# A change to a kernel

A Trainium2 kernel in Tile. Each change is traced through the code before it is run; then its result is given, and at the end why.

## The inputs

From the reference program:

~~~python
D_MODEL = 2048
BATCH = 1
SEQ = 256
DEPTH = 1
CHUNK = 64
PLE_DIM = 256
EPS = 1e-6
ATT_HEAD_DIM = 64
ATT_WIDTH = D_MODEL // 2
ATT_HEADS = ATT_WIDTH // ATT_HEAD_DIM
BAND_CHUNKS = 9
MAX_REL_DIST = 256
GLA_HEADS = 4
GLA_WIDTH = D_MODEL // 2
GLA_DV = GLA_WIDTH // GLA_HEADS
GLA_KEY_WIDTH = GLA_WIDTH // 2
GLA_DK = GLA_KEY_WIDTH // GLA_HEADS
GLA_GATE_RANK = 16
GLA_GATE_TAU = 16.0
MIX_WIDTH = ATT_WIDTH + GLA_WIDTH
IN_SPLITS = (ATT_WIDTH, ATT_WIDTH, ATT_WIDTH,
             GLA_KEY_WIDTH, GLA_KEY_WIDTH,
             GLA_WIDTH, GLA_WIDTH,
             GLA_GATE_RANK)
IN_PROJ_WIDTH = sum(IN_SPLITS)
D_FF = 5632
CONV_WIDTH = 3
HEAD_DIM = 128
ATTN_HEADS = 8
RET_HEADS = 8
ATTN_WIDTH = ATTN_HEADS * HEAD_DIM
RET_WIDTH = RET_HEADS * HEAD_DIM
MIX_WIDTH_2 = ATTN_WIDTH + RET_WIDTH
IN_COLS = 3 * ATTN_WIDTH + 4 * RET_WIDTH
D_FF_2 = -(-(8 * D_MODEL) // (3 * 256)) * 256
MOBA_BLOCK = 256
MOBA_TOPK = 3
MOBA_Q_CHUNK = 32
RET_CHUNK = 128
RMS_EPS = 1e-6
def setup_inputs(seed=0):
    out = dict(first_inputs(seed))
    for name, value in second_inputs(seed + 1).items():
        if name != "x":
            out[name + "_2"] = value
    return out
def setup_inputs(seed=0):
    import zlib
    import numpy as np
    out = dict(_drawn_inputs(seed))
    spreads = {}
    factors = {'b_ffn_conv': 3.295,
     'norm_ple_w': 5.771,
     'q_norm_2': 8.0,
     'k_norm_2': 8.0,
     'g_ret_2': 2.937,
     'g_ple_2': 22.1,
     'b_ple_gate_2': 200.0}
    for name, (base, spread) in spreads.items():
        noise = np.random.default_rng([zlib.crc32(name.encode()), seed]).standard_normal(out[name].shape)
        drawn = base * np.exp(spread * noise) if base else spread * noise
        out[name] = __import__('jax').numpy.asarray(drawn.astype(out[name].dtype))
    for name, factor in factors.items():
        out[name] = (out[name] * factor).astype(out[name].dtype)
    return out
~~~

## The kernel

This version passes the check below. Parts that the changes do not touch are left out, as marked.

~~~python
import numpy as np
import concourse.bass as bass
from concourse import mybir
F32 = mybir.dt.float32
F32R = mybir.dt.float32r
I32 = mybir.dt.int32
AF = mybir.ActivationFunctionType
ALU = mybir.AluOpType
PSUM = bass.MemoryType.PSUM
P = 128
T = 256
D = 2048
KT = D // P
FF = 5632
EPS = 1e-6
FMIN = float(np.finfo(np.float32).min)
NEG = -1e30
HALVES = ((0, 24), (24, 44))
def weight_plan():
    tiles = []
    def gemm(kts, chunks):
        for ch in chunks:
            for k in range(kts[0], kts[1], 2):
                tiles.append((k, ch))
    def cols(name, bounds):
        return [[(name, a, b)] for a, b in bounds]
    def even(name, lo, hi, step=512):
        return cols(name, [(c, c + step) for c in range(lo, hi, step)])
# ... lines 29 to 51 left out
def plan_offsets(tiles):
    out, off = [], 0
    for k, ch in tiles:
        w = sum(b - a for _, a, b in ch)
        out.append((off, w))
        off += P * 2 * w
    return out, off
VEC = [
# ... lines 60 to 64 left out
VOFF = {}
_o = 0
for _n, _w in VEC:
    VOFF[_n] = _o
    _o += _w
NV = _o
class Net:
    LOADS = 5
    AHEAD = 2
    def __init__(self, nc, tc, pools, ins, out):
        self.nc, self.tc = nc, tc
        self.sp, self.wp, self.ps = pools
        self.ins, self.out = ins, out
        self.plan = weight_plan()
        self.offs, _ = plan_offsets(self.plan)
        self.i = 0
        self.raw, self.H, self.L = {}, {}, {}
        self.ev, self.side = [], []
        self.done = set()
        self.nacc = 0
        self.forced = []
    def t(self, tag, shape, dt=F32, bufs=1, name=None):
        return self.sp.tile(shape, dt, tag=tag, name=name or tag, bufs=bufs)
    def psum(self, tag, bufs):
        return self.ps.tile([P, 512], F32, tag=tag, name=tag, bufs=bufs)
    def acc(self):
        return self.psum("acc", 4)
    def sc(self):
        return self.psum("sc", 2)
    def tr(self):
        return self.psum("tr", 1)
    def pv(self):
        return self.psum("pv", 1)
    def load(self, i):
        if i >= len(self.plan):
            return
        off, w = self.offs[i]
        r = self.wp.tile([P, 1024], F32, tag="raw", name="raw", bufs=5)
        self.nc.sync.dma_start(
            r[:, : 2 * w], self.ins["weights"][off : off + P * 2 * w].rearrange("(p f) -> p f", p=P))
        self.raw[i] = r
    def split(self, i):
        if i >= len(self.plan):
            return
        w2 = 2 * self.offs[i][1]
        r = self.raw.pop(i)
        h = self.wp.tile([P, 1024], F32R, tag="wh", name="wh", bufs=3)
        l = self.wp.tile([P, 1024], F32R, tag="wl", name="wl", bufs=3)
        self.nc.scalar.activation(h[:, :w2], r[:, :w2], AF.Copy)
        self.nc.vector.tensor_sub(l[:, :w2], r[:, :w2], h[:, :w2].bitcast(F32))
        self.H[i], self.L[i] = h, l
    def prime(self, n0, n1):
        for i in range(n0, n1):
            self.load(i)
    def slot(self):
        i = self.i
        self.i += 1
        self.load(i + self.LOADS)
        self.split(i + self.AHEAD)
        self.tick()
        return self.H.pop(i), self.L.pop(i), self.offs[i][1]
    def step(self, q, j=0):
        g = q[j]
        try:
            next(g)
        except StopIteration:
            q.remove(g)
    def tick(self):
        if self.ev:
            self.step(self.ev)
        if self.side:
            self.step(self.side)
    def need(self, key):
        n = 0
        while key not in self.done:
            n += 1
            assert n < 10000 and (self.ev or self.side), key
            self.tick()
        if n:
            self.forced.append((self.i, key, n))
    def wait(self, key):
        while key not in self.done:
            yield
    def begin_chunk(self):
        c = self.nacc
        self.nacc += 1
        if c >= 2:
            self.need(("acc", c - 2))
        return c, [self.acc(), self.acc()]
    def mm(self, out, lhsT, rhs, start, stop, **kw):
        self.nc.tensor.matmul(out, lhsT, rhs, start=start, stop=stop, skip_group_check=True, **kw)
    def prod_b(self, acts, acc, width=512):
# ... lines 157 to 172 left out
    def prod_a(self, acts, acc, width=512):
# ... lines 174 to 190 left out
    def chunk(self, kind, acts, evict, width=512):
        c, acc = self.begin_chunk()
        (self.prod_a if kind == "A" else self.prod_b)(acts, acc, width)
        def run():
            yield from evict(acc)
            self.done.add(("acc", c))
        self.ev.append(run())
    def v2(self, ap):
        return ap.rearrange("p (b t) -> p b t", b=2)
    def bc2(self, ap):
        return ap.unsqueeze(1).broadcast_to([P, 2, ap.shape[-1]])
    def col(self, name, j):
        o = VOFF[name] + j
        return self.vec[:, o : o + 1]
    def rsqrt(self, y, m, n):
        nc = self.nc
        sh = self.t("nsh", [P, 16], I32, bufs=2)[:, :n]
        tt = self.t("nt", [P, 16], F32, bufs=2)[:, :n]
        nc.vector.tensor_single_scalar(sh, m.bitcast(I32), 1, ALU.logical_shift_right)
        nc.vector.tensor_scalar(y.bitcast(I32), sh, -1.0, float(0x5F3759DF), ALU.mult, ALU.add)
        nc.vector.tensor_scalar(m, m, -0.5, None, ALU.mult)
        for _ in range(3):
            nc.vector.tensor_mul(tt, y, y)
            nc.vector.tensor_mul(tt, tt, m)
            nc.vector.scalar_tensor_tensor(y, tt, 1.5, y, ALU.add, ALU.mult)
    def hilo(self, R, j, src, scale):
        nc = self.nc
        hi, lo = R[:, j, 0, :], R[:, j, 1, :]
        nc.scalar.activation(hi, src, AF.Copy, scale=scale)
        nc.vector.scalar_tensor_tensor(lo, src, scale, hi.bitcast(F32), ALU.mult, ALU.subtract)
    def square_sum(self, src, sq, first):
        nc = self.nc
        if first:
            nc.scalar.activation(sq, src, AF.Square)
        else:
            s = self.t("tq", [P, 512], bufs=2)
            s = self.v2(s)
            nc.scalar.activation(s, src, AF.Square)
            nc.vector.tensor_add(sq, sq, s)
    def new_sq(self, tag="sq"):
        return self.v2(self.t(tag, [P, 512], bufs=1))
    def region(self, n, name):
        return self.t(f"R{n}", [P, 8, 2, T], F32R, name=name)
    def acts_of(self, regions, n, key):
        return [(regions[k // 8][:, k % 8, 0, :], regions[k // 8][:, k % 8, 1, :], (key, k)) for k in range(n)]
    def col_sums(self, sq):
        nc = self.nc
        s = self.t("ty", [P, 512], bufs=3)[:, :T]
        nc.vector.tensor_add(s, sq[:, 0, :], sq[:, 1, :])
        ss = self.pv()
        for t in range(2):
            self.mm(ss[:, t * P : t * P + P], s[:, t * P : t * P + P], self.ones, True, True)
        return ss[:, 0 : 2 * P : P]
    def spread(self, colv, dst):
        b = self.pv()
        for t in range(2):
            self.mm(b[:, t * P : t * P + P], colv[:, t : t + 1].broadcast_to([P, P]), self.ident, True, True)
        self.nc.scalar.activation(dst, b[:, :T], AF.Copy)
    def row_scale(self, sq, key):
        nc = self.nc
        rc = self.t("rc", [P, 2], bufs=3)
        rb = self.t("rb", [P, T], bufs=3)
        def run():
            ss = self.col_sums(sq)
            m = self.t("nm", [P, 16], bufs=2)[:, :2]
            nc.vector.tensor_scalar(m, ss, 1.0 / D, EPS, ALU.mult, ALU.add)
            self.rsqrt(rc, m, 2)
            yield
            self.spread(rc, rb)
            self.done.add(key)
            yield
        return rc, rb, run()
    def consts(self):
        nc, ins = self.nc, self.ins
        self.vec = self.t("vec", [P, NV])
        nc.scalar.dma_start(self.vec, ins["vec"])
        self.X = self.t("X", [P, KT, T])
        self.ident = self.t("ident", [P, P])
        self.ones = self.t("ones", [P, P])
        nc.gpsimd.memset(self.ones, 1.0)
    def late_consts(self):
        nc, ins = self.nc, self.ins
        nc.scalar.dma_start(self.ident, ins["ident"])
        self.gmask = self.t("gmask", [P, P], I32)
        nc.scalar.dma_start(self.gmask, ins["gmask"])
        self.up16 = self.t("up16", [16, 512])
        nc.scalar.dma_start(self.up16, ins["up16"])
    def build(self):
        nc = self.nc
        self.consts()
        R = [self.region(0, "h0a"), self.region(1, "h0b")]
        sq = self.new_sq()
        for q in range(8):
            nc.sync.dma_start(self.X[:, 2 * q : 2 * q + 2, :], self.ins["xT"][:, 2 * q : 2 * q + 2, :])
            if q < self.LOADS:
                self.load(q)
            if q == 1:
                self.late_consts()
        def first(q):
            for k in (2 * q, 2 * q + 1):
                self.hilo(R[k // 8], k % 8, self.X[:, k, :], self.col("norm_mix_w", k))
                self.done.add(("h", k))
        first(0)
        self.split(0)
        first(1)
        self.split(1)
        def rest():
            for q in range(2, 8):
                first(q)
                if q % 2:
                    yield
            for q in range(8):
                self.square_sum(self.X[:, 2 * q : 2 * q + 2, :], sq, q == 0)
                if q % 4 == 3:
                    yield
            yield from rs
            self.done.add("h_end")
        self.rc, self.rb, rs = self.row_scale(sq, "rs1")
        self.ev.append(rest())
        self.mix1(self.acts_of(R, KT, "h"))
        self.ffn(1)
        self.ple(1)
        self.mix2()
        self.ffn(2)
        self.ple(2)
        assert self.i == len(self.plan)
        while self.ev or self.side:
            self.tick()
    def mix1(self, acts):
        nc = self.nc
        rc, rb = self.rc, self.rb
# ... lines 322 to 324 left out
        vg = self.t("S8b", [P, 2, 1024], name="vg")
        R4 = self.t("R4", [P, 4, 4, T], name="gla")
        gq, gk, ga, gz = (R4[:, i] for i in range(4))
        glr = self.t("glr", [P, 2, 16])
        def scaled_b(dst, scale):
            def ev(acc):
                yield from self.wait("rs1")
                for b in range(2):
                    nc.vector.scalar_tensor_tensor(
                        dst[:, 2 * b : 2 * b + 2, :], self.v2(acc[b]), scale, self.bc2(rb), ALU.mult, ALU.mult)
                    yield
            return ev
        def scaled_a(dst, c0, w, key=None, extra=None):
            def ev(acc):
                yield from self.wait("rs1")
                for t in range(2):
                    nc.scalar.activation(dst[:, t, c0 : c0 + w], acc[t][:, :w], AF.Copy, scale=rc[:, t : t + 1])
                    if extra is not None:
                        nc.vector.tensor_scalar(extra[:, t, :], acc[t][:, w : w + 16], rc[:, t : t + 1], None, ALU.mult)
                    yield
                if key:
                    self.done.add(key)
            return ev
# ... lines 348 to 356 left out
        def start():
            yield from self.wait("va")
            yield from side
            self.done.add("att1")
        self.side.append(start())
        self.chunk("B", acts, scaled_b(gq, 128 ** -0.5))
        def evk(acc):
            yield from scaled_b(gk, 1.0)(acc)
            self.done.add("gk")
        self.chunk("B", acts, evk)
        self.chunk("A", acts, scaled_a(vg, 0, 512))
        self.chunk("A", acts, scaled_a(vg, 512, 512, "vg"))
        st = {}
        self.side.append(self.gla(gq, gk, ga, gz, glr, vg, st))
        def evr(c):
            def ev(acc):
                yield from self.wait(("go", 3))
                rg = ga.rearrange("p a t -> p (a t)").rearrange("p (a t) -> p a t", a=2)
                for t in range(2):
                    nc.scalar.activation(rg[:, t, :], acc[t], AF.Silu, scale=rc[:, t : t + 1])
                yield
                o, rs = st["o"], st["rs"]
                for h in range(2):
                    for t in range(2):
                        hh = 2 * c + h
                        seg = o[:, t, hh * 256 : hh * 256 + 256]
                        nc.vector.scalar_tensor_tensor(
                            seg, seg, rs[:, hh * 2 + t : hh * 2 + t + 1], rg[:, t, h * 256 : h * 256 + 256], ALU.mult, ALU.mult)
                yield
                if c == 0:
                    yield from self.wait("att1")
                    st["Y1"] = self.region(3, "y1b")
                for h in range(2):
                    hh = 2 * c + h
                    pt = self.sc()
                    for b in range(2):
                        for t in range(2):
                            nc.tensor.transpose(pt[:, b * T + t * P : b * T + t * P + P],
                                                o[:, t, hh * 256 + b * P : hh * 256 + b * P + P], self.ident)
                    for b in range(2):
                        self.hilo(st["Y1"], 2 * hh + b, pt[:, b * T : b * T + T], self.col("gla_norm_w", b))
                        self.done.add(("y", 8 + 2 * hh + b))
                    yield
# ... lines 400 to 403 left out
        c, acc = self.begin_chunk()
# ... lines 405 to 407 left out
    def out_proj(self, acts, c0, acc0, r0, regs, wname, key):
        R = [self.region(r, f"{key}{r}") for r in regs]
        sq = self.new_sq()
        self.hR, self.hkey = R, key
        self.rc, self.rb, rs = self.row_scale(sq, (key, "rs"))
        for c in range(4):
            if c == 0:
                n, acc = c0, acc0
            else:
                n, acc = self.begin_chunk()
            self.prod_b(acts, acc)
            self.ev.append(self.ev_resid(n, acc, c, R, sq, wname, key, rs))
    def ev_resid(self, n, acc, c, R, sq, wname, key, rs):
        nc = self.nc
        for q in range(2):
            k0 = 4 * c + 2 * q
            x = self.X[:, k0 : k0 + 2, :]
            nc.vector.tensor_add(x, x, self.v2(acc[q]))
            if q == 1:
                self.done.add(("acc", n))
            for k in (k0, k0 + 1):
                self.hilo(R[k // 8], k % 8, self.X[:, k, :], self.col(wname, k))
                self.done.add((key, k))
            self.square_sum(x, sq, k0 == 0)
            yield
        if c == 3:
            yield from rs
    def att1(self, qT, kT, va, Y0):
        nc = self.nc
        bias, Pm, PT, st = {}, {}, {}, {}
        def fetch(g):
            if g < 8:
                b = self.t("aB", [P, 2, T], bufs=2)
                nc.sync.dma_start(b, self.ins["bias"][:, 2 * g : 2 * g + 2, :])
                nc.gpsimd.memset(b[0:64, :, 192:256], FMIN)
                bias[g] = b
        def scores(h):
            if h % 2 == 0:
                fetch(h // 2 + 1)
            b = bias[h // 2][:, h % 2, :]
            hp, blk = slice((h % 2) * 64, (h % 2) * 64 + 64), h // 2
            s = self.sc()
            self.mm(s[:, 0:128], qT[hp, blk, 0:128], kT[hp, blk, 0:128], True, True)
            self.mm(s[:, 128:384], qT[hp, blk, 128:256], kT[hp, blk, :], True, True)
            self.softmax(h, s, [b[:, 128:256], b], FMIN, Pm)
        for g in range(1):
            fetch(g)
        for s in range(18):
# ... lines 456 to 467 left out
            yield
    def softmax(self, h, s, masks, floor, Pm, scale=(None, None)):
        nc = self.nc
        p = self.t("aP", [P, 384], bufs=2)
# ... lines 472 to 487 left out
    def turn(self, h, Pm, PT):
        nc = self.nc
        p = Pm.pop(h)
        t = self.tr()
        for i in range(3):
            nc.tensor.transpose(t[:, i * P : i * P + P], p[:, i * P : i * P + P], self.ident)
        o = self.t("aT", [P, 384], bufs=2)
        nc.scalar.activation(o, t[:, :384], AF.Copy)
        PT[h] = o
    def values(self, h, PT, v, out, cols):
        p = PT.pop(h)
        self.mm(out[:, 0:T], v[:, 0, cols], p[:, 0:256], True, False)
        self.mm(out[:, P:T], v[:, 1, cols], p[:, 256:384], False, True)
    def hilo_plain(self, R, j, src):
        nc = self.nc
        nc.scalar.activation(R[:, j, 0, :], src, AF.Copy)
        nc.vector.tensor_sub(R[:, j, 1, :], src, R[:, j, 0, :].bitcast(F32))
    def gla(self, gq, gk, ga, gz, glr, vg, st):
        nc = self.nc
        flat = lambda a: a.rearrange("p a t -> p (a t)")
        zf, af, qf, kf = flat(gz), flat(ga), flat(gq), flat(gk)
        reset = self.t("g4", [P, 1024], name="greset")
        nc.gpsimd.memset(reset, 1.0)
        nc.gpsimd.memset(reset.rearrange("p (c t) -> p c t", t=64)[:, :, 0:1], 0.0)
        pt = self.tr()
        for t in range(2):
            nc.tensor.transpose(pt[0:16, t * P : t * P + P], glr[:, t, :], self.ident)
        glT = self.t("glT", [16, T])
        nc.scalar.activation(glT, pt[0:16, :T], AF.Copy)
        yield
        for g in range(2):
            z = self.sc()
            for b in range(2):
                j = 2 * g + b
                self.mm(z[:, b * T : b * T + T], self.up16[:, j * P : j * P + P], glT, True, True)
                nc.vector.tensor_scalar(gz[:, j, :], z[:, b * T : b * T + T], self.col("b_gla_gate", j), None, ALU.add)
        yield
        nc.scalar.activation(af, zf, AF.Abs)
        nc.scalar.activation(af, af, AF.Exp, scale=-1.0)
        yield
        nc.scalar.activation(af, af, AF.Ln, bias=1.0)
        nc.vector.scalar_tensor_tensor(zf, zf, 0.0, af, ALU.min, ALU.subtract)
        yield
        nc.vector.tensor_tensor_scan(af, reset, zf, 0.0, ALU.mult, ALU.add)
        yield
        ge = self.t("g4", [P, 1024], name="ge")
        dec = self.t("gdec", [P, 16])
        ch = lambda a: a.rearrange("p (c t) -> p c t", t=64)
        nc.scalar.activation(ge, af, AF.Exp, scale=1.0 / 16)
        yield from self.wait("gk")
        nc.vector.tensor_mul(qf, qf, ge)
        nc.vector.tensor_copy(dec.unsqueeze(2), ch(ge)[:, :, 63:64])
        yield
        nc.vector.tensor_sub(ch(zf), ch(af)[:, :, 63:64].broadcast_to([P, 16, 64]), ch(af))
        nc.scalar.activation(ge, af, AF.Exp, scale=-1.0 / 16)
        nc.scalar.activation(zf, zf, AF.Exp, scale=1.0 / 16)
        yield
        nc.vector.tensor_mul(ge, ge, kf)
# ... lines 546 to 548 left out
        kinv = ge.rearrange("p (a t) -> p a t", a=4)
        yield from self.wait("vg")
        o = self.t("S8a", [P, 2, 1024], name="go")
        ss = self.t("gss", [P, 8])
        rs = self.t("grs", [P, 8])
        st["o"], st["rs"] = o, rs
        for h in range(4):
            hs = slice(h * 256, h * 256 + 256)
            am = self.t("gAm", [P, 2, P], bufs=2)
            nc.gpsimd.memset(am, 0.0)
            kt = self.tr()
            at = self.sc()
            for t in range(2):
                ts = slice(t * P, t * P + P)
                nc.tensor.transpose(kt[:, ts], gz[:, h, ts], self.ident)
                self.mm(at[:, ts], kinv[:, h, ts], gq[:, h, ts], True, True)
            ke = self.t("gke", [P, T], bufs=1)
            nc.scalar.activation(ke, kt[:, :T], AF.Copy)
            nc.vector.copy_predicated(am, self.bc2(self.gmask), self.v2(at[:, :T]))
            yield
            u0, u1 = self.sc(), self.tr()
            S = self.t("gS", [P, 3, T])
            for c in range(3):
                r = slice((c % 2) * 64, (c % 2) * 64 + 64)
                u = u1[:, :T] if c == 2 else u0[:, c * T : c * T + T]
                self.mm(u, ke[r, (c // 2) * P : (c // 2) * P + P], vg[r, c // 2, hs], True, True)
                if c == 0:
                    nc.vector.tensor_copy(S[:, 0, :], u)
                else:
                    nc.vector.scalar_tensor_tensor(S[:, c, :], S[:, c - 1, :], dec[:, 4 * h + c : 4 * h + c + 1], u, ALU.mult, ALU.add)
            yield
            po = self.sc()
            for t in range(2):
                ot = po[:, t * T : t * T + T]
                self.mm(ot, am[:, t, :], vg[:, t, hs], t == 0, False)
                for c in (2 * t, 2 * t + 1):
                    if c == 0:
                        continue
                    r = slice((c % 2) * 64, (c % 2) * 64 + 64)
                    self.mm(ot[r], gq[:, h, c * 64 : c * 64 + 64], S[:, c - 1, :], False, True)
                sq = self.t("tq", [P, 512], bufs=2)
                nc.scalar.activation(sq[:, :T], ot, AF.Square, accum_out=ss[:, 2 * h + t : 2 * h + t + 1])
                nc.vector.tensor_copy(o[:, t, hs], ot)
            yield
        m = self.t("nm", [P, 16], bufs=2)[:, :8]
        nc.vector.tensor_scalar(m, ss, 1.0 / 256, EPS, ALU.mult, ALU.add)
        self.rsqrt(rs, m, 8)
        self.done.add(("go", 3))
        yield
    def ffn(self, blk):
        nc = self.nc
        hk = self.hkey
        acts = self.acts_of(self.hR, KT, hk)
        regs = (2, 3, 4) if blk == 1 else (0, 1, 4)
        hn = (0, 1) if blk == 1 else (2, 3)
        rb, rskey = self.rb, (hk, "rs")
        key = f"p{blk}"
        for half, (a, b) in enumerate(HALVES):
            G = [self.region(r, f"g{blk}{half}{r}") for r in regs]
            gk = f"g{blk}{half}"
            for c in range(a // 2, b // 2):
                ev = self.ev_glu1 if blk == 1 else self.ev_glu2
                self.chunk("B", acts, ev(c, c - a // 2, G, gk, rb, rskey))
            gacts = self.acts_of(G, b - a, gk)
            if half:
                R = [self.region(r, f"hp{r}") for r in hn]
# ... lines 615 to 624 left out
    def ev_add(self, n, acc, c):
        for q in range(2):
            x = self.X[:, 4 * c + 2 * q : 4 * c + 2 * q + 2, :]
            self.nc.vector.tensor_add(x, x, self.v2(acc[q]))
            yield
        self.done.add(("acc", n))
    def put_g(self, G, gk, j, src):
        nc = self.nc
        R = G[j // 8]
        hi, lo = R[:, j % 8 : j % 8 + 2, 0, :], R[:, j % 8 : j % 8 + 2, 1, :]
        nc.scalar.activation(hi, src, AF.Copy)
        nc.vector.tensor_sub(lo, src, hi.bitcast(F32))
        self.done.add((gk, j))
        self.done.add((gk, j + 1))
    def ev_glu1(self, c, cl, G, gk, rb, rskey):
        nc = self.nc
        def ev(acc):
            yield from self.wait(rskey)
            ys = []
            for q in range(2):
                u = self.t("tU", [P, 2, T + 2], bufs=2)
                nc.gpsimd.memset(u[:, :, 0:2], 0.0)
                nc.vector.tensor_mul(u[:, :, 2 : T + 2], self.v2(acc[q]), self.bc2(rb))
                yield
                y = self.v2(self.t("ty", [P, 512], bufs=3))
                for b in range(2):
                    j = q * 44 + 2 * c + b
                    nc.scalar.activation(y[:, b, :], u[:, b, 0:T], AF.Identity, scale=self.col("cw0", j), bias=self.col("b_ffn_conv", j))
                    nc.vector.scalar_tensor_tensor(y[:, b, :], u[:, b, 1 : T + 1], self.col("cw1", j), y[:, b, :], ALU.mult, ALU.add)
                    nc.vector.scalar_tensor_tensor(y[:, b, :], u[:, b, 2 : T + 2], self.col("cw2", j), y[:, b, :], ALU.mult, ALU.add)
                ys.append(y)
                yield
            nc.scalar.activation(ys[0], ys[0], AF.Gelu_apprx_tanh)
            nc.vector.tensor_mul(ys[1], ys[0], ys[1])
            self.put_g(G, gk, 2 * cl, ys[1])
            yield
        return ev
    def ev_glu2(self, c, cl, G, gk, rb, rskey):
        nc = self.nc
        def ev(acc):
            yield from self.wait(rskey)
            g = self.v2(self.t("ty", [P, 512], bufs=3))
            nc.vector.tensor_mul(g, self.v2(acc[0]), self.bc2(rb))
            s = self.v2(self.t("ty", [P, 512], bufs=3))
            nc.vector.tensor_mul(s, self.v2(acc[1]), self.bc2(rb))
            yield
            nc.scalar.activation(g, g, AF.Silu)
            nc.vector.tensor_mul(s, s, g)
            yield
            self.put_g(G, gk, 2 * cl, s)
            yield
        return ev
    def ple(self, blk):
# ... lines 678 to 680 left out
        rb, rskey = self.rb, (hk, "rs")
# ... lines 682 to 692 left out
        for c in range(4):
# ... lines 694 to 696 left out
            def gate(acc=acc, sig=sig, c=c):
                yield from self.wait(rskey)
                for q in range(2):
                    s = self.v2(self.t("ty", [P, 512], bufs=3))
                    nc.vector.tensor_mul(s, self.v2(acc[q]), self.bc2(rb))
                    if blk == 1:
                        nc.scalar.activation(s, s, AF.Sigmoid)
                    else:
                        for b in range(2):
                            nc.scalar.activation(s[:, b, :], s[:, b, :], AF.Sigmoid, bias=self.col("b_ple_gate_2", 4 * c + 2 * q + b))
                    sig.append(s)
# ... lines 708 to 710 left out
            def both(acc=acc, sig=sig, c=c, pj=pj, n=n, gate=gate):
                yield from gate()
                self.done.add(("acc", n))
                yield
                yield from self.wait(("pj", blk, c))
                yield from self.ev_ple(blk, c, pj, sig, ex)
                self.done.add(("ple", blk, c))
            g = both()
            self.ev.append(g)
            self.prod_b(pacts, pj)
            self.done.add(("pj", blk, c))
        if blk == 1:
            self.ex = ex
    def ev_ple(self, blk, c, pj, sig, ex):
        nc = self.nc
        for q in range(2):
            k0 = 4 * c + 2 * q
            x = self.X[:, k0 : k0 + 2, :]
            s = sig[q]
            nc.vector.tensor_mul(s, s, self.v2(pj[q]))
            nc.vector.tensor_add(x, x, s)
            if blk == 2:
                nc.sync.dma_start(self.out[:, k0 : k0 + 2, :], x)
                continue
            self.square_sum(x, ex["sq"], k0 == 0)
            for k in (k0, k0 + 1):
                nc.vector.tensor_scalar(self.X[:, k, :], self.X[:, k, :], self.col("final_norm_w", k), None, ALU.mult)
                self.hilo(ex["R"][k // 8], k % 8, self.X[:, k, :], self.col("g_mix_2", k))
                self.done.add(("m2", k))
            yield
            self.square_sum(x, ex["sqw"], k0 == 0)
            yield
    def mix2(self):
        nc, ins = self.nc, self.ins
        ex = self.ex
        acts = self.acts_of(ex["R"], KT, "m2")
        rf = self.t("rc", [P, 2], bufs=3, name="rf")
        rfb = self.t("rb", [P, T], bufs=3, name="rfb")
        rc = self.t("rc", [P, 2], bufs=3, name="rc2")
        rb = self.t("rb", [P, T], bufs=3, name="rb2")
        r2 = self.t("r2", [P, 2])
        tabs = self.t("g4", [P, 4, 2, P], name="tabs")
        ropeA = self.t("tU", [P, 2, T + 2], bufs=2, name="ropeA").rearrange("p a t -> p (a t)")[:, :512].rearrange("p (s t d) -> p s t d", s=2, t=2)
        nc.scalar.dma_start(ropeA, ins["ropeA"])
        qk = self.t("aP", [P, 384], bufs=2, name="qkn")[:, :T].rearrange("p (a d) -> p a d", a=2)
        nc.scalar.dma_start(qk, ins["qkn"])
        tr_ = self.t("tabR", [P, 2, T])
        nc.scalar.dma_start(tr_, ins["ropeR"])
        mask = self.t("aB", [P, 2, T], bufs=2, name="cmask").rearrange("p a t -> p (a t)")[:, :T]
        nc.scalar.dma_start(mask, ins["cmask"])
        def prep():
            yield from self.wait(("ple", 1, 3))
            ss = self.col_sums(ex["sq"])
            m = self.t("nm", [P, 16], bufs=2)[:, :2]
            nc.vector.tensor_scalar(m, ss, 1.0 / D, EPS, ALU.mult, ALU.add)
            self.rsqrt(rf, m, 2)
            yield
            ss = self.col_sums(ex["sqw"])
            m = self.t("nm", [P, 16], bufs=2)[:, :2]
            nc.vector.tensor_mul(r2, rf, rf)
            nc.vector.scalar_tensor_tensor(m, ss, 1.0 / D, r2, ALU.mult, ALU.mult)
            nc.vector.tensor_scalar(m, m, EPS, None, ALU.add)
            self.rsqrt(rc, m, 2)
            nc.vector.tensor_mul(rc, rc, rf)
            nc.vector.tensor_mul(r2, rc, rc)
            nc.vector.tensor_scalar(r2, r2, 1.0 / P, None, ALU.mult)
            yield
            self.spread(rf, rfb)
            yield
            self.spread(rc, rb)
            self.done.add("rs2")
            for i in range(2):
                nc.vector.tensor_mul(tabs[:, 2 * i], ropeA[:, 0], self.bc2(qk[:, i, :]))
                for h in range(2):
                    a, b = slice(h * 64, h * 64 + 64), slice(64 - h * 64, 128 - h * 64)
                    nc.vector.tensor_mul(tabs[:, 2 * i + 1, :, a], ropeA[:, 1, :, a],
                                         qk[:, i, b].unsqueeze(1).broadcast_to([P, 2, 64]))
            yield
            for i in range(2):
                nc.vector.tensor_mul(tr_[:, i, :], tr_[:, i, :], rb)
            self.done.add("tabs")
            yield
            for j in range(8):
                x = self.X[:, 2 * j : 2 * j + 2, :]
                nc.vector.tensor_mul(x, x, self.bc2(rfb))
                yield
            self.done.add("x2")
        self.side.append(prep())
        R1 = self.t("R1", [P, 2, 8, T], name="aqk")
        R4 = self.t("R4", [P, 2, 8, T], name="rqk")
        rsq = self.t("rsq", [P, 2, 8])
        def ev_norm(c, which):
            def ev(acc):
                yield from self.wait("tabs")
                for t in range(2):
                    a4 = acc[t].rearrange("p (h d) -> p h d", h=4)
                    sq = self.t("tq", [P, 512], bufs=2)
                    nc.scalar.activation(sq, acc[t], AF.Square)
                    z = self.t("ty", [P, 512], bufs=3).rearrange("p (h d) -> p h d", h=4)
                    w = self.t("ty", [P, 512], bufs=3).rearrange("p (h d) -> p h d", h=4)
                    cs = tabs[:, 2 * which, t, :].unsqueeze(1).broadcast_to([P, 4, P])
                    nc.vector.tensor_mul(z, a4, cs)
                    for h in range(2):
                        a, b = slice(h * 64, h * 64 + 64), slice(64 - h * 64, 128 - h * 64)
                        sn = tabs[:, 2 * which + 1, t, a].unsqueeze(1).broadcast_to([P, 4, 64])
                        nc.vector.tensor_mul(w[:, :, a], a4[:, :, b], sn)
                    yield
                    ss = self.t("nm", [P, 16], bufs=2)[:, :4]
                    nc.vector.tensor_reduce(ss, sq.rearrange("p (h d) -> p h d", h=4), mybir.AxisListType.X, ALU.add)
                    nc.vector.tensor_scalar(ss, ss, r2[:, t : t + 1], EPS, ALU.mult, ALU.add)
                    rs = rsq[:, t, 4 * c : 4 * c + 4] if which == 0 else self.t("rsk", [P, 4])
                    self.rsqrt(rs, ss, 4)
                    nc.vector.tensor_scalar(rs, rs, rc[:, t : t + 1], 128 ** -0.5 if which == 0 else 1.0, ALU.mult, ALU.mult)
                    yield
                    nc.vector.tensor_add(z, z, w)
                    if which:
                        nc.vector.tensor_mul(z, z, rs.unsqueeze(2).broadcast_to([P, 4, P]))
                    yield
                    pt = self.sc()
                    for h in range(4):
                        nc.tensor.transpose(pt[:, h * P : h * P + P], z[:, h, :], self.ident)
                    nc.scalar.activation(R1[:, which, 4 * c : 4 * c + 4, t * P : t * P + P],
                                         pt.rearrange("p (h d) -> p h d", h=4), AF.Copy)
                    yield
            return ev
        def ev_a(dst, c0, key=None):
            def ev(acc):
                yield from self.wait("rs2")
                for t in range(2):
                    nc.scalar.activation(dst[:, t, c0 : c0 + 512], acc[t], AF.Copy, scale=rc[:, t : t + 1])
                    yield
                if key:
                    self.done.add(key)
            return ev
        def ev_rope(c, which):
            def ev(acc):
                yield from self.wait("tabs")
                for q in range(2):
                    a2 = self.v2(acc[q])
                    z = R4[:, which, 4 * c + 2 * q : 4 * c + 2 * q + 2, :]
                    w = self.v2(self.t("ty", [P, 512], bufs=3))
                    nc.vector.tensor_mul(z, a2, self.bc2(tr_[:, 0, :]))
                    for h in range(2):
                        a, b = slice(h * 64, h * 64 + 64), slice(64 - h * 64, 128 - h * 64)
                        nc.vector.tensor_mul(w[a], a2[b], tr_[b, 1, :].unsqueeze(1).broadcast_to([64, 2, T]))
                    yield
                    nc.vector.tensor_add(z, z, w)
                    yield
# ... lines 859 to 867 left out
        def att():
            yield from self.wait("av")
            yield from self.att2(R1, av, rsq, mask, Y0)
            self.done.add("att2")
        self.side.append(att())
        for c in range(2):
            self.chunk("B", acts, ev_rope(c, 0))
# ... lines 875 to 880 left out
        def ret():
            yield from self.wait("rv")
            yield from self.ret2(R4, rv, st)
        self.side.append(ret())
        def evg(c):
            def ev(acc):
                if c == 0:
                    yield from self.wait("att2")
                rg = self.t("g4", [P, 2, 512], name="rg")
                for t in range(2):
                    nc.scalar.activation(rg[:, t, :], acc[t], AF.Silu, scale=rc[:, t : t + 1])
                yield
                yield from self.wait(("ro", c))
                o, rs = st["o"], st["rs"]
                for h in range(4):
                    hh = 4 * c + h
                    for t in range(2):
                        seg = o[:, t, hh * P : hh * P + P]
                        nc.vector.scalar_tensor_tensor(seg, seg, rs[:, hh * 2 + t : hh * 2 + t + 1],
                                                       rg[:, t, h * P : h * P + P], ALU.mult, ALU.mult)
                    if h % 2:
                        yield
                if c == 0:
                    st["Y1"] = self.region(1, "y2b")
                for g in range(2):
                    pt = self.sc()
                    for h in range(2):
                        hh = 4 * c + 2 * g + h
                        for t in range(2):
                            nc.tensor.transpose(pt[:, h * T + t * P : h * T + t * P + P], o[:, t, hh * P : hh * P + P], self.ident)
                    for h in range(2):
                        hh = 4 * c + 2 * g + h
                        self.hilo(st["Y1"], hh, pt[:, h * T : h * T + T], self.col("g_ret_2", hh))
                        self.done.add(("z", 8 + hh))
                    yield
# ... lines 916 to 919 left out
        c, acc = self.begin_chunk()
# ... lines 921 to 923 left out
        self.out_proj(acts_y, c, acc, 0, (2, 3), "g_ffn_2", "f2")
    def att2(self, R1, av, rsq, mask, Y0):
        Pm, PT = {}, {}
        for s in range(10):
# ... lines 928 to 946 left out
        ss = self.t("gss2", [P, 16])
        rs = self.t("grs2", [P, 16])
        st["o"], st["rs"] = o, rs
        sT, po = {}, None
        def decayed(h):
            dk = self.t("dk", [P, 384], bufs=2)
            nc.sync.dma_start(dk, self.ins["decay"][:, h, :])
            q, k = R4[:, 0, h], R4[:, 1, h]
            s = self.sc()
            self.mm(s[:, 0:256], k[:, 0:128], q[:, :], True, True)
            self.mm(s[:, 256:384], k[:, 128:256], q[:, 128:256], True, True)
            d = self.t("aP", [P, 384], bufs=2, name="sT")
            nc.vector.tensor_mul(d, s[:, :384], dk)
            sT[h] = d
# ... lines 961 to 986 left out
def tables():
# ... lines 988 to 991 left out
    def cs(inv):
        ang = (pos[:, None] * inv[None, :]).astype(np.float64)
        return np.cos(ang).astype(f), np.sin(ang).astype(f)
    ca, sa = cs(inv_a)
    C = np.concatenate([ca, ca], 1)
    S = np.concatenate([-sa, sa], 1)
# ... lines 998 to 1019 left out
    flat = np.empty(total, np.float32)
    for (k, ch), (off, w) in zip(plan, offs):
        dst = flat[off : off + P * 2 * w].reshape(P, 2, w)
# ... lines 1023 to 1035 left out
    def up(a, n):
        return a.T.reshape(n, P, a.shape[0]).transpose(1, 0, 2)
# ... lines 1038 to 1045 left out
def body(nc, tc, ins, out):
    with tc.tile_pool(name="sp", bufs=1) as sp, tc.tile_pool(name="wp", bufs=1) as wp, \
            tc.tile_pool(name="ps", bufs=1, space=PSUM) as ps:
        with tc.manual_schedule():
            net = Net(nc, tc, (sp, wp, ps), ins, out)
            net.build()
    return net
def kernel(**inputs):
# ... lines 1054 to 1058 left out
    ins = {n: nc.dram_tensor(n, a.shape, mybir.dt.from_np(a.dtype), kind="ExternalInput").ap() for n, a in arrays.items()}
    out = nc.dram_tensor("out", (P, KT, T), F32, kind="ExternalOutput").ap()
# ... lines 1061 to 1066 left out
~~~

## The check

Each version is built for the chip and then run in the instruction-level simulator with its race detector on. The run must end, and the outputs must be finite and agree with the reference within bounds. A version can fail by a data race, a semaphore race, a deadlock, NaN or inf, wrong values, a read of memory that it has not written, or a refusal by the build. The simulator fills memory that was never written with NaN and refuses most reads of bytes that still belong to an earlier tile. Tile gives a tile its slot at its first write; tiles of one tag take their slots in the order in which the code first writes them, while other ready work may be reordered; a deadlock over slots is found when the kernel is built. The race detector takes semaphore waits and drains, with what follows from them, as order. Queue order serves between TensorE's matmuls and transposes, except in the row-tile case below; on another engine it does not order a compute instruction's write after an earlier compute instruction's read, whatever the distance. It also counts as data races, when nothing orders them, two engines on one PSUM bank and 32-partition quadrant, reads included; two matmuls from different row tiles of one tiling mode into one bank and quadrant; and two Pool instructions in which different Q7 cores both read or both write the same 16 partitions, the cores being counted from each operand's start partition. A wait on an engine's compute instruction covers its earlier compute instructions. Most reads of SBUF or PSUM bytes last written under another tensor's name are refused, padding included.

## Change 1, to the kernel above

~~~diff
--- before.py
+++ after.py
@@ -70,7 +70,7 @@
 NV = _o
 class Net:
     LOADS = 5
-    AHEAD = 2
+    AHEAD = 3
     def __init__(self, nc, tc, pools, ins, out):
         self.nc, self.tc = nc, tc
         self.sp, self.wp, self.ps = pools
@@ -108,8 +108,8 @@
             return
         w2 = 2 * self.offs[i][1]
         r = self.raw.pop(i)
-        h = self.wp.tile([P, 1024], F32R, tag="wh", name="wh", bufs=3)
-        l = self.wp.tile([P, 1024], F32R, tag="wl", name="wl", bufs=3)
+        h = self.wp.tile([P, 1024], F32R, tag="wh", name="wh", bufs=4)
+        l = self.wp.tile([P, 1024], F32R, tag="wl", name="wl", bufs=4)
         self.nc.scalar.activation(h[:, :w2], r[:, :w2], AF.Copy)
         self.nc.vector.tensor_sub(l[:, :w2], r[:, :w2], h[:, :w2].bitcast(F32))
         self.H[i], self.L[i] = h, l
@@ -248,13 +248,15 @@
         self.nc.scalar.activation(dst, b[:, :T], AF.Copy)
     def row_scale(self, sq, key):
         nc = self.nc
-        rc = self.t("rc", [P, 2], bufs=3)
-        rb = self.t("rb", [P, T], bufs=3)
+        rc = self.t("rc", [P, 2], bufs=2)
+        rb = self.t("rb", [P, T], bufs=2)
         def run():
+            yield
             ss = self.col_sums(sq)
             m = self.t("nm", [P, 16], bufs=2)[:, :2]
             nc.vector.tensor_scalar(m, ss, 1.0 / D, EPS, ALU.mult, ALU.add)
             self.rsqrt(rc, m, 2)
+            yield
             yield
             self.spread(rc, rb)
             self.done.add(key)
@@ -273,8 +275,6 @@
         nc.scalar.dma_start(self.ident, ins["ident"])
         self.gmask = self.t("gmask", [P, P], I32)
         nc.scalar.dma_start(self.gmask, ins["gmask"])
-        self.up16 = self.t("up16", [16, 512])
-        nc.scalar.dma_start(self.up16, ins["up16"])
     def build(self):
         nc = self.nc
         self.consts()
@@ -293,7 +293,8 @@
         first(0)
         self.split(0)
         first(1)
-        self.split(1)
+        for i in range(1, self.AHEAD):
+            self.split(i)
         def rest():
             for q in range(2, 8):
                 first(q)
@@ -383,6 +384,7 @@
                         nc.vector.scalar_tensor_tensor(
                             seg, seg, rs[:, hh * 2 + t : hh * 2 + t + 1], rg[:, t, h * 256 : h * 256 + 256], ALU.mult, ALU.mult)
                 yield
+                yield
                 if c == 0:
                     yield from self.wait("att1")
                     st["Y1"] = self.region(3, "y1b")
@@ -428,6 +430,8 @@
             for k in (k0, k0 + 1):
                 self.hilo(R[k // 8], k % 8, self.X[:, k, :], self.col(wname, k))
                 self.done.add((key, k))
+                if k == k0:
+                    yield
             self.square_sum(x, sq, k0 == 0)
             yield
         if c == 3:
@@ -506,20 +510,22 @@
         nc = self.nc
         flat = lambda a: a.rearrange("p a t -> p (a t)")
         zf, af, qf, kf = flat(gz), flat(ga), flat(gq), flat(gk)
+        up16 = self.t("ty", [P, 512], bufs=3, name="up16")[0:16]
+        nc.scalar.dma_start(up16, self.ins["up16"])
         reset = self.t("g4", [P, 1024], name="greset")
         nc.gpsimd.memset(reset, 1.0)
         nc.gpsimd.memset(reset.rearrange("p (c t) -> p c t", t=64)[:, :, 0:1], 0.0)
         pt = self.tr()
         for t in range(2):
             nc.tensor.transpose(pt[0:16, t * P : t * P + P], glr[:, t, :], self.ident)
-        glT = self.t("glT", [16, T])
+        glT = self.t("gke", [P, T], name="glT")[0:16]
         nc.scalar.activation(glT, pt[0:16, :T], AF.Copy)
         yield
         for g in range(2):
             z = self.sc()
             for b in range(2):
                 j = 2 * g + b
-                self.mm(z[:, b * T : b * T + T], self.up16[:, j * P : j * P + P], glT, True, True)
+                self.mm(z[:, b * T : b * T + T], up16[:, j * P : j * P + P], glT, True, True)
                 nc.vector.tensor_scalar(gz[:, j, :], z[:, b * T : b * T + T], self.col("b_gla_gate", j), None, ALU.add)
         yield
         nc.scalar.activation(af, zf, AF.Abs)
@@ -552,9 +558,9 @@
         ss = self.t("gss", [P, 8])
         rs = self.t("grs", [P, 8])
         st["o"], st["rs"] = o, rs
-        for h in range(4):
-            hs = slice(h * 256, h * 256 + 256)
-            am = self.t("gAm", [P, 2, P], bufs=2)
+        ams, kes, Ss = {}, {}, {}
+        def first(h):
+            am = ams[h] = self.v2(self.t("dk", [P, 384], bufs=2, name="gAm")[:, :T])
             nc.gpsimd.memset(am, 0.0)
             kt = self.tr()
             at = self.sc()
@@ -562,33 +568,46 @@
                 ts = slice(t * P, t * P + P)
                 nc.tensor.transpose(kt[:, ts], gz[:, h, ts], self.ident)
                 self.mm(at[:, ts], kinv[:, h, ts], gq[:, h, ts], True, True)
-            ke = self.t("gke", [P, T], bufs=1)
+            ke = kes[h] = self.t("gke", [P, T], bufs=1)
             nc.scalar.activation(ke, kt[:, :T], AF.Copy)
             nc.vector.copy_predicated(am, self.bc2(self.gmask), self.v2(at[:, :T]))
-            yield
-            u0, u1 = self.sc(), self.tr()
-            S = self.t("gS", [P, 3, T])
+        def second(h):
+            hs = slice(h * 256, h * 256 + 256)
+            ke = kes.pop(h)
+            u0, u1 = self.pv(), self.tr()
+            S = Ss[h] = self.t("gS", [P, 3, T])
             for c in range(3):
                 r = slice((c % 2) * 64, (c % 2) * 64 + 64)
-                u = u1[:, :T] if c == 2 else u0[:, c * T : c * T + T]
+                u = u1[:, :T] if c == 1 else u0[:, c // 2 * T : c // 2 * T + T]
                 self.mm(u, ke[r, (c // 2) * P : (c // 2) * P + P], vg[r, c // 2, hs], True, True)
+            for c in range(3):
+                u = u1[:, :T] if c == 1 else u0[:, c // 2 * T : c // 2 * T + T]
                 if c == 0:
-                    nc.vector.tensor_copy(S[:, 0, :], u)
+                    nc.scalar.activation(S[:, 0, :], u, AF.Copy)
                 else:
                     nc.vector.scalar_tensor_tensor(S[:, c, :], S[:, c - 1, :], dec[:, 4 * h + c : 4 * h + c + 1], u, ALU.mult, ALU.add)
-            yield
+        def third(h):
+            hs = slice(h * 256, h * 256 + 256)
+            am, S = ams.pop(h), Ss.pop(h)
             po = self.sc()
             for t in range(2):
+                self.mm(po[:, t * T : t * T + T], am[:, t, :], vg[:, t, hs], t == 0, False)
+            for c in (1, 2, 3):
+                r = slice((c % 2) * 64, (c % 2) * 64 + 64)
+                ot = po[:, (c // 2) * T : (c // 2) * T + T]
+                self.mm(ot[r], gq[:, h, c * 64 : c * 64 + 64], S[:, c - 1, :], False, True)
+            for t in range(2):
                 ot = po[:, t * T : t * T + T]
-                self.mm(ot, am[:, t, :], vg[:, t, hs], t == 0, False)
-                for c in (2 * t, 2 * t + 1):
-                    if c == 0:
-                        continue
-                    r = slice((c % 2) * 64, (c % 2) * 64 + 64)
-                    self.mm(ot[r], gq[:, h, c * 64 : c * 64 + 64], S[:, c - 1, :], False, True)
                 sq = self.t("tq", [P, 512], bufs=2)
                 nc.scalar.activation(sq[:, :T], ot, AF.Square, accum_out=ss[:, 2 * h + t : 2 * h + t + 1])
                 nc.vector.tensor_copy(o[:, t, hs], ot)
+        for s in range(6):
+            if s >= 2:
+                third(s - 2)
+            if 1 <= s < 5:
+                second(s - 1)
+            if s < 4:
+                first(s)
             yield
         m = self.t("nm", [P, 16], bufs=2)[:, :8]
         nc.vector.tensor_scalar(m, ss, 1.0 / 256, EPS, ALU.mult, ALU.add)
@@ -732,7 +751,9 @@
             if blk == 2:
                 nc.sync.dma_start(self.out[:, k0 : k0 + 2, :], x)
                 continue
+            yield
             self.square_sum(x, ex["sq"], k0 == 0)
+            yield
             for k in (k0, k0 + 1):
                 nc.vector.tensor_scalar(self.X[:, k, :], self.X[:, k, :], self.col("final_norm_w", k), None, ALU.mult)
                 self.hilo(ex["R"][k // 8], k % 8, self.X[:, k, :], self.col("g_mix_2", k))
@@ -744,22 +765,24 @@
         nc, ins = self.nc, self.ins
         ex = self.ex
         acts = self.acts_of(ex["R"], KT, "m2")
-        rf = self.t("rc", [P, 2], bufs=3, name="rf")
-        rfb = self.t("rb", [P, T], bufs=3, name="rfb")
-        rc = self.t("rc", [P, 2], bufs=3, name="rc2")
-        rb = self.t("rb", [P, T], bufs=3, name="rb2")
+        rf = self.t("rc", [P, 2], bufs=2, name="rf")
+        rfb = self.t("rb", [P, T], bufs=2, name="rfb")
+        sc = {}
         r2 = self.t("r2", [P, 2])
         tabs = self.t("g4", [P, 4, 2, P], name="tabs")
         ropeA = self.t("tU", [P, 2, T + 2], bufs=2, name="ropeA").rearrange("p a t -> p (a t)")[:, :512].rearrange("p (s t d) -> p s t d", s=2, t=2)
         nc.scalar.dma_start(ropeA, ins["ropeA"])
         qk = self.t("aP", [P, 384], bufs=2, name="qkn")[:, :T].rearrange("p (a d) -> p a d", a=2)
         nc.scalar.dma_start(qk, ins["qkn"])
-        tr_ = self.t("tabR", [P, 2, T])
+        tr_ = self.t("gS", [P, 3, T], name="tabR")[:, 0:2, :]
         nc.scalar.dma_start(tr_, ins["ropeR"])
         mask = self.t("aB", [P, 2, T], bufs=2, name="cmask").rearrange("p a t -> p (a t)")[:, :T]
         nc.scalar.dma_start(mask, ins["cmask"])
         def prep():
             yield from self.wait(("ple", 1, 3))
+            rc = sc["c"] = self.t("rc", [P, 2], bufs=2, name="rc2")
+            rb = self.t("rb", [P, T], bufs=2, name="rb2")
+            yield
             ss = self.col_sums(ex["sq"])
             m = self.t("nm", [P, 16], bufs=2)[:, :2]
             nc.vector.tensor_scalar(m, ss, 1.0 / D, EPS, ALU.mult, ALU.add)
@@ -802,6 +825,8 @@
         def ev_norm(c, which):
             def ev(acc):
                 yield from self.wait("tabs")
+                zs, sqs = [], []
+                ss = self.t("rss", [P, 2, 4])
                 for t in range(2):
                     a4 = acc[t].rearrange("p (h d) -> p h d", h=4)
                     sq = self.t("tq", [P, 512], bufs=2)
@@ -815,20 +840,26 @@
                         sn = tabs[:, 2 * which + 1, t, a].unsqueeze(1).broadcast_to([P, 4, 64])
                         nc.vector.tensor_mul(w[:, :, a], a4[:, :, b], sn)
                     yield
-                    ss = self.t("nm", [P, 16], bufs=2)[:, :4]
-                    nc.vector.tensor_reduce(ss, sq.rearrange("p (h d) -> p h d", h=4), mybir.AxisListType.X, ALU.add)
-                    nc.vector.tensor_scalar(ss, ss, r2[:, t : t + 1], EPS, ALU.mult, ALU.add)
-                    rs = rsq[:, t, 4 * c : 4 * c + 4] if which == 0 else self.t("rsk", [P, 4])
-                    self.rsqrt(rs, ss, 4)
-                    nc.vector.tensor_scalar(rs, rs, rc[:, t : t + 1], 128 ** -0.5 if which == 0 else 1.0, ALU.mult, ALU.mult)
-                    yield
                     nc.vector.tensor_add(z, z, w)
+                    nc.vector.tensor_reduce(ss[:, t, :], sq.rearrange("p (h d) -> p h d", h=4), mybir.AxisListType.X, ALU.add)
+                    nc.vector.tensor_scalar(ss[:, t, :], ss[:, t, :], r2[:, t : t + 1], EPS, ALU.mult, ALU.add)
+                    zs.append(z)
+                    yield
+                rs = self.t("rsk", [P, 2, 4])
+                flat = lambda a: a.rearrange("p a b -> p (a b)")
+                self.rsqrt(flat(rs), flat(ss), 8)
+                for t in range(2):
+                    dst = rsq[:, t, 4 * c : 4 * c + 4] if which == 0 else rs[:, t, :]
+                    nc.vector.tensor_scalar(dst, rs[:, t, :], sc["c"][:, t : t + 1], 128 ** -0.5 if which == 0 else 1.0, ALU.mult, ALU.mult)
+                yield
+                for t in range(2):
                     if which:
-                        nc.vector.tensor_mul(z, z, rs.unsqueeze(2).broadcast_to([P, 4, P]))
-                    yield
+                        nc.vector.tensor_mul(zs[t], zs[t], rs[:, t, :].unsqueeze(2).broadcast_to([P, 4, P]))
+                yield
+                for t in range(2):
                     pt = self.sc()
                     for h in range(4):
-                        nc.tensor.transpose(pt[:, h * P : h * P + P], z[:, h, :], self.ident)
+                        nc.tensor.transpose(pt[:, h * P : h * P + P], zs[t][:, h, :], self.ident)
                     nc.scalar.activation(R1[:, which, 4 * c : 4 * c + 4, t * P : t * P + P],
                                          pt.rearrange("p (h d) -> p h d", h=4), AF.Copy)
                     yield
@@ -837,7 +868,7 @@
             def ev(acc):
                 yield from self.wait("rs2")
                 for t in range(2):
-                    nc.scalar.activation(dst[:, t, c0 : c0 + 512], acc[t], AF.Copy, scale=rc[:, t : t + 1])
+                    nc.scalar.activation(dst[:, t, c0 : c0 + 512], acc[t], AF.Copy, scale=sc["c"][:, t : t + 1])
                     yield
                 if key:
                     self.done.add(key)
@@ -888,7 +919,7 @@
                     yield from self.wait("att2")
                 rg = self.t("g4", [P, 2, 512], name="rg")
                 for t in range(2):
-                    nc.scalar.activation(rg[:, t, :], acc[t], AF.Silu, scale=rc[:, t : t + 1])
+                    nc.scalar.activation(rg[:, t, :], acc[t], AF.Silu, scale=sc["c"][:, t : t + 1])
                 yield
                 yield from self.wait(("ro", c))
                 o, rs = st["o"], st["rs"]
~~~

### Trace

1. The hunks, in order.
- `AHEAD` 2 to 3; `wh`, `wl` bufs 3 to 4.
- `row_scale`: `rc`, `rb` bufs 3 to 2, extra yields.
- `up16` leaves `late_consts` and becomes a `ty` tile in `gla`.
- `build` splits tiles 1 and 2.
- Extra yields in `evr`, `ev_resid`, `ev_ple`.
- `glT` moves to tag `gke`; `am` moves to tag `dk`.
- The `gla` head loop becomes the pipeline `first/second/third`; `u0` moves from `sc` to `pv`, and `u1` (`tr`) now holds c=1.
- `mix2`: `rc2`, `rb2` are allocated in `prep`; `tabR` moves to tag `gS`.
- `ev_norm` keeps both `z` tiles and runs one `rsqrt` of width 8 with a new tag `rss` and a wider `rsk`; `sc["c"]` replaces `rc`.

2. Weight pipeline. `slot` i splits i+3 and then pops i, so `wh` tiles i..i+3 are live: 4, equal to bufs. The new tile takes the slot of i-1, whose matmuls were traced before this `slot` call. Loads 0..4 are issued at q=0..4, before `split(2)` pops `raw[2]`. `load(i+5)` takes the slot of raw i, split three slots earlier. Both rings close.

3. SBUF growth per partition. Added: `wh`, `wl` 2 x 4096 = 8192 B, `rss` 32 B, `rsk` 16 B more. Removed: `up16` 2048, `glT` 1024, `gAm` 2 x 1024, `tabR` 2048, one `rb` 1024, one `rc` 8, total 8200 B. The net is about +40 B before padding. The full total needs lines that are left out and cannot be formed.

4. `rc`/`rb` with two slots. Write order: rs1, the first `out_proj` scale, any scale made in the hidden parts of `ffn`/`ple` (`ple` reads `self.rb`), then `rf`, `rc2`, f2, and so on. `rf` and `rc2` take the slots of the two earlier tiles; their readers (`ev_glu1`, `gate`) finish before `("ple", 1, 3)`, which `prep` waits for. The f2 scale takes `rf`'s slot. The last reader of `rfb` is the `x2` loop at the end of `prep`, which sits in `side` ahead of `att`, so it is traced long before `out_proj`. `sc["c"]` is set before "rs2" and "tabs", and `evg` runs after those. No reader is traced after its slot is retaken.

5. `up16` in `ty`. The DMA writes partitions 0:16, columns 0:512. The matmuls one step later read `up16[:, j*128 : j*128+128]`, j=0..3, all written under that name. Between the two steps only an `ev` step runs; `scaled_a`, `scaled_b` and `evr` allocate no `ty`. The slot is held for one tick.

6. `gke` with one slot. `glT` is read by the four gate matmuls, then `ke` 0 follows. In step s the order is `third(s-2)`, `second(s-1)`, `first(s)`, so at s=1 `second(0)` reads `ke` 0 before `first(1)` writes `ke` 1; s=4 reads `ke` 3. `gS`: at s=2 `third(0)` reads S0 before `second(1)` writes S1; s=5 reads S3. `dk`: `am` 0 and 1 are live at s=1; at s=2 `third(0)` frees slot 0 before `first(2)` memsets. `tabR` takes `gS` only in `mix2`, and reads only `[:, 0:2, :]`, which its DMA writes. Every reader precedes the next writer.

7. PSUM in `second`. c=0: `ke[0:64]`, output `u0[:, 0:256]`; c=1: `ke[64:128]`, output `u1[:, :256]`; c=2: `ke[0:64, 128:256]`, output `u0[:, 256:512]`. The Trainium skill, page "PSUM — Partial Sum Buffer", warns that different row tiles may not write one bank together. Here c=0 and c=2 share row tile 0 in `pv`, and c=1 has `tr` alone. The c=2 `start` clears bits, not data, and nothing accumulates onto c=0. ScalarE copies `u0[:, :256]` to `S[:, 0]`; VectorE reads `u0[:, 256:]` after `S[:, 1]`, which waits on `S[:, 0]`, so the two engines are ordered on that bank. `u1` is consumed inside `second`, before `first` writes `kt` to `tr`. Whether `att1` holds `pv` across a yield is left out, but `side` runs only entry 0, so `gla` starts after `att1` ends.

8. PSUM in `third`. `t == 0` starts the bank and writes columns 0:256; t=1 finds clear bits and overwrites 256:512. c=1 adds on partitions 64:128, columns 0:256; c=2 on 0:64 and c=3 on 64:128, columns 256:512. All bits were set by the `am` matmuls, and all operands have 128 rows. The sums equal the old ones. The same-bank ScalarE and VectorE reads are within one tile, which Tile serializes.

9. `ev_norm`, tag `ty`, bufs 3. Old order: z0, w0, transposes of z0, then z1, w1. New order: z0 slot A, w0 slot B; `tensor_add(z, z, w)` is w0's last reader; z1 slot C; w1 is the fourth tile. Live at w1's first write: z0 and z1, since z0 is read by the transposes traced three yields later. B is free. Does w1 get B, or the slot of the tile three back, z0? If slots come from a free pool, w1 gets B once the add completes. If `tc.manual_schedule()` rotates the slots, w1 waits for the release of z0. That release needs the transposes of z0. For `which` = 0 these need only `tensor_add` at t=0 in data terms, but under a manual schedule TensorE runs in trace order, and three ticks of product matmuls come first. Those need `wl` splits on VectorE.

10. Following that chain. The w1 multiply is traced in tick n (slot i, after `split(i+3)`). The transposes of z0 are traced at tick n+4, after the matmuls of slots i..i+3, whose splits are all traced before w1. So for `which` = 0 even rotation leaves TensorE able to reach them, unless those matmuls need an `acc` bank, freed by the w1 multiply itself. For `which` = 1 the transposes need `tensor_mul(zs[t], zs[t], rs...)`, which needs `rsqrt` of `ss[:, 1, :]`, traced on VectorE after w1's write; in VectorE's FIFO that stands behind w1, a true cycle under rotation. Tile allocates a tag's slots from a free pool at first write, and at most three `ty` tiles of this generator are live, so the cycle does not form from these lines. The Trainium skill does not say how a manual schedule assigns slots.

11. Other `ty` users during `ev_norm`. It starts after "tabs"; `col_sums` in `prep` precedes that, and the `x2` loop allocates none. `ev` runs one generator at a time. `tq`: sq0 is reduced before sq1 matters. `rsqrt` with n=8 fits `[P, 16]`; `rss` is written for both t before the read. `rsk` is fully written by `rsqrt`, then scaled per t with the same factors as before.

12. Yields. In `ev_resid` the `("acc", n)` key is still set after the last `acc` read. In `ev_ple` the squares into `ex["sq"]` still precede the `final_norm_w` scaling. `pj` is read before the new yields. Longer generators make `need` tick more; how `pj` is allocated is left out.

13. Weighing. No printed line forces a race, a stale read or a wrong sum. The riskiest access is the first write of w1 in `ty` while z0 and z1 are live; it is closed by `nc.vector.tensor_add(z, z, w)` at t=0, which frees w0's slot first. Should slots rotate instead, a build-time deadlock would come first; a space refusal is a smaller risk. The forecast is a pass.

Verdict before the run: it passes the check (chance of passing: 57 in 100).

### Result

The version passed the check.

## Why change 1 passed

A near version failed with a data race:

~~~text
PsumBankConflict: PSUM bank conflict (core 0): PE WRITE(pv_3024) and the earlier PE WRITE(pv_3024) both use PSUM bank 4, partitions 0-31, and nothing orders them: the earlier instruction is PE instruction #1879 and engine PE is only synchronized with PE instructions through #1865. PSUM collision: two Tensor Engine matmuls from different row tiles (stationary operands at SBUF partitions 0 and 64, tiling mode 64x128) write the same PSUM bank quadrant (partitions 0-127 and 0-127) without ordering. The PE array runs different row tiles of one tiling mode concurrently; on trn2 this is NRT error 1004 (PSUM_COLLISION) at 4 or more fp32 columns per matmul and silently wrong sums at 1-2 columns.
[cut]
~~~

From that version to this one:

~~~diff
--- before.py
+++ after.py
@@ -511,5 +511,5 @@
         flat = lambda a: a.rearrange("p a t -> p (a t)")
         zf, af, qf, kf = flat(gz), flat(ga), flat(gq), flat(gk)
-        up16 = self.t("tU", [16, 512], bufs=2, name="up16")
+        up16 = self.t("ty", [P, 512], bufs=3, name="up16")[0:16]
         nc.scalar.dma_start(up16, self.ins["up16"])
         reset = self.t("g4", [P, 1024], name="greset")
@@ -519,5 +519,5 @@
         for t in range(2):
             nc.tensor.transpose(pt[0:16, t * P : t * P + P], glr[:, t, :], self.ident)
-        glT = self.t("gke", [16, T], name="glT")
+        glT = self.t("gke", [P, T], name="glT")[0:16]
         nc.scalar.activation(glT, pt[0:16, :T], AF.Copy)
         yield
@@ -579,8 +579,8 @@
             for c in range(3):
                 r = slice((c % 2) * 64, (c % 2) * 64 + 64)
-                u = u1[:, :T] if c == 2 else u0[:, c * T : c * T + T]
+                u = u1[:, :T] if c == 1 else u0[:, c // 2 * T : c // 2 * T + T]
                 self.mm(u, ke[r, (c // 2) * P : (c // 2) * P + P], vg[r, c // 2, hs], True, True)
             for c in range(3):
-                u = u1[:, :T] if c == 2 else u0[:, c * T : c * T + T]
+                u = u1[:, :T] if c == 1 else u0[:, c // 2 * T : c // 2 * T + T]
                 if c == 0:
                     nc.scalar.activation(S[:, 0, :], u, AF.Copy)
~~~

The weakest place is the three state matmuls in `second`. Their stationary operands `ke[r, ...]` have 64 rows, starting at partitions 0, 64 and 0 for c = 0, 1, 2. The Trainium skill, page "PSUM — Partial Sum Buffer", states that different row tiles may not write one bank at once; the message says the same.

The line that holds is `u = u1[:, :T] if c == 1 else u0[:, c // 2 * T : c // 2 * T + T]`. Only the two partition-0 matmuls share `pv` (columns 0:256 and 256:512), and c = 1 writes `tr`.

The near version kept `u1[:, :T] if c == 2 else u0[:, c * T : c * T + T]`, so c = 0 and c = 1 went back to back into `u0`. They are the pair in the message: both write `pv_3024`, with stationary operands at partitions 0 and 64, and no other line that differs between the two versions feeds a matmul into `pv`.

The original kernel has that same selection. There `nc.vector.tensor_copy(S[:, 0, :], u)` stood between the two matmuls, and Tile's same-bank ordering across engines made c = 1 wait for the copy, which waited for c = 0. Splitting matmuls and evacuation into two loops removed that chain. Undoing this selection alone, in both loops: not run; the passing version also changed `up16` and `glT`.

On a chip. No chip run of this version is shown, and a pass in the simulator leaves that open.

The trace in hindsight. Step 7 decided it: it assigned each matmul its row tile and bank.

Step 9 miscounts. "three yields later" and "three ticks of product matmuls" should both be four: four yields lie between w1's write and the transposes of z0, as step 10's "n+4" has it.

Step 12 is wrong that `pj` is read before the new yields. That holds only within one pass of `ev_ple`: `pj[1]` is read in the second pass, after the two new yields of the first. The pass shows that this did no harm.

Step 13 ranked w1 in `ty` as the riskiest access; the near version failed at `u0`.

The pass settles that three `ty` slots cause no deadlock and that SBUF space suffices. Steps 4, 7 (`pv` in `att1`) and 12 (`pj`) rested on left-out lines; step 10 guessed how a manual schedule assigns slots.

To carry over. When a change gathers 64-row matmuls into one loop and moves their evacuation to a later loop, list each stationary operand's start partition against its PSUM tile. Matmuls from different row tiles of one tiling mode that write one bank and quadrant conflict, once the other engine's read between them is gone, unless a wait or an explicit drain orders them; separate banks, as here, avoid it.
